# A change to a kernel

A Trainium2 kernel in Tile. Each change is traced through the code before it is run; then its result is given, and at the end why.

## The inputs

From the reference program:

~~~python
D_MODEL = 1024
BATCH = 1
SEQ = 256
DEPTH = 2
MEM_LEN = 256
LRU_WIDTH = D_MODEL // 2
LRU_BLOCKS = 8
LRU_BLOCK_DIM = LRU_WIDTH // LRU_BLOCKS
LRU_CONV = 4
LRU_C = 8.0
NSA_HEADS = 8
NSA_KV_HEADS = 2
HEAD_DIM = 64
CMP_LEN = 32
CMP_STRIDE = 16
CMP_HIDDEN = 128
SEL_BLOCK = 64
SEL_TOP = 16
WINDOW = 512
NSA_QBLOCK = 64
ROPE_THETA = 500000.0
ROT_DIM = HEAD_DIM // 4
SC_WIDTH = D_MODEL
SC_CONV = 3
XA_HEADS = 4
XA_HEAD_DIM = D_MODEL // XA_HEADS
N_GROUPS = 4
EXPERTS_PER_GROUP = 4
N_EXPERTS = N_GROUPS * EXPERTS_PER_GROUP
TOP_K = 2
D_EXPERT = D_MODEL // 2
EPS = 1e-6
NEG = -1e30
FORCE = 1e9
N_EVEN = (DEPTH + 1) // 2
N_ODD = DEPTH // 2
MIX_WIDTH = LRU_WIDTH + NSA_HEADS * HEAD_DIM
EVEN_SPLITS = (LRU_WIDTH, LRU_WIDTH, NSA_HEADS * HEAD_DIM) + (NSA_KV_HEADS * HEAD_DIM,) * 6 + (NSA_HEADS * 3,)
EVEN_PROJ = int(sum(EVEN_SPLITS))
EVEN_OFFSETS = tuple(int(o) for o in np.cumsum(EVEN_SPLITS)[:-1])
kernel_name = 'hybrid_rglru_nsa_shortconv_hmoe'
~~~

The reference program's inputs, by name, type and shape:

~~~text
x: float32 [1, 256, 1024]
mem: float32 [1, 256, 1024]
positions: int32 [1, 256]
norm_mix: float32 [2, 1024]
norm_xattn: float32 [2, 1024]
norm_mem: float32 [2, 1024]
norm_ffn: float32 [2, 1024]
norm_final: float32 [1024]
even_w_in: float32 [1, 1024, 2328]
even_w_out: float32 [1, 1024, 1024]
lru_conv_w: float32 [1, 4, 512]
lru_conv_b: float32 [1, 512]
lru_w_r: float32 [1, 8, 64, 64]
lru_b_r: float32 [1, 512]
lru_w_i: float32 [1, 8, 64, 64]
lru_b_i: float32 [1, 512]
lru_lambda: float32 [1, 512]
nsa_cmp_pos_k: float32 [1, 32, 64]
nsa_cmp_w1_k: float32 [1, 2048, 128]
nsa_cmp_w2_k: float32 [1, 128, 64]
nsa_cmp_pos_v: float32 [1, 32, 64]
nsa_cmp_w1_v: float32 [1, 2048, 128]
nsa_cmp_w2_v: float32 [1, 128, 64]
odd_w_in: float32 [1, 1024, 3072]
odd_conv_w: float32 [1, 3, 1024]
odd_w_out: float32 [1, 1024, 1024]
xa_wq: float32 [2, 1024, 1024]
xa_wk: float32 [2, 1024, 1024]
xa_wv: float32 [2, 1024, 1024]
xa_wo: float32 [2, 1024, 1024]
moe_w_group: float32 [2, 1024, 4]
moe_b_group: float32 [2, 4]
moe_w_expert: float32 [2, 1024, 16]
moe_b_expert: float32 [2, 16]
moe_w_gate: float32 [2, 16, 1024, 512]
moe_w_up: float32 [2, 16, 1024, 512]
moe_w_down: float32 [2, 16, 512, 1024]
~~~

## The kernel

This version passes the check below. Parts that the changes do not touch are left out, as marked.

~~~python
from contextlib import ExitStack, nullcontext
import numpy as np
import concourse.bass as bass
import concourse.tile as tile
from concourse import mybir
from concourse._compat import with_exitstack
F32 = mybir.dt.float32
F32R = mybir.dt.float32r
BF16 = mybir.dt.bfloat16
F16 = mybir.dt.float16
I32 = mybir.dt.int32
AF = mybir.ActivationFunctionType
ALU = mybir.AluOpType
AX = mybir.AxisListType
PSUM = bass.MemoryType.PSUM
D = 1024
T = 256
TT = 2
J = 8
NEG = -1e30
EPS = 1e-6
NE = 16
DE = 512
CAP = 64
NX = 7
SCALE = 1024.0
BREAK = 4
ROWS_PAIRS = 6
C_GELU = 0.7978845608028654
A_GELU = 0.044715
def bits(v, n):
    m, e = np.frexp(v)
    return float(np.ldexp(np.floor(np.ldexp(m, n)), int(e) - n))
def pieces(v, n, count):
    out = []
    for _ in range(count - 1):
        p = bits(v, n)
        out.append(p)
        v -= p
    out.append(float(np.float32(v)))
    return out
TWO_PI = pieces(6.283185307179586476925286766559, 10, 5)
INV_FREQ = [float(v) for v in (500000.0 ** (-np.arange(8) / 8.0)).astype(np.float32)]
@with_exitstack
def hybrid_trunk_kernel(ctx: ExitStack, tc: tile.TileContext, x, mem, positions, norm_mix, norm_xattn,
# ... lines 46 to 51 left out
    V, S, P, G = nc.vector, nc.scalar, nc.tensor, nc.gpsimd
    const = ctx.enter_context(tc.tile_pool(name="const", bufs=1))
    act8 = ctx.enter_context(tc.tile_pool(name="act8", bufs=4))
    kvp = ctx.enter_context(tc.tile_pool(name="kvp", bufs=1))
    spl = ctx.enter_context(tc.tile_pool(name="spl", bufs=3))
    sm = ctx.enter_context(tc.tile_pool(name="sm", bufs=2))
    wpool = ctx.enter_context(tc.tile_pool(name="wpool", bufs=6))
    psum = {t: ctx.enter_context(tc.tile_pool(name="ps" + t, bufs=n, space=PSUM))
            for t, n in (("A", 3), ("B", 2), ("C", 2), ("O", 1))}
    mctx = ExitStack()
    mix = mctx.enter_context(tc.tile_pool(name="mix", bufs=1))
    def bank(tag, name="ps"):
        return psum[tag].tile([128, 512], F32, tag=tag, name=name + tag)
    def busy(w, src, n, pinned=False):
        ps = bank("O", "busy")
        for _ in range(n):
            (mm if pinned else P.matmul)(ps[:, 0:src.free_size()], w, src, start=True, stop=True)
    def b8(name, dt=F32):
        return act8.tile([128, 2048], dt, tag="b8", name=name)
    def x8(shape, name, dt=F32):
        return extra.tile(shape, dt, tag="x", name=name)
    def first(n=4000):
        return tc.high_priority(offset=n)
    def mm(out, w, src, **how):
        tc.keep_in_program_order(P.matmul(out, w, src, **how))
    def behind(ins, other):
        tc.add_manual_dep(ins.ins, other.ins.name,
                          mybir.DependencyInfo(mybir.DependencyClass.NoSync, mybir.DependencyReason.DATA))
    def turn(out, src):
        tc.keep_in_program_order(P.transpose(out, src, ident))
    ones_b = const.tile([128, 128], BF16, name="ones_b")
    V.memset(ones_b, 1.0)
    busy(ones_b, ones_b[:, None, :].to_broadcast([128, 4, 128]), 16)
    h = const.tile([128, TT, D], F32, name="h")
    for tt in range(TT):
        nc.sync.dma_start(h[:, tt, :], x[0, tt * 128:(tt + 1) * 128, :])
    jp = mix.tile([128, 128], I32, name="jp")
    G.iota(jp, pattern=[[1, 128]], base=0, channel_multiplier=-1)
    ident = const.tile([128, 128], F32, name="ident")
    V.tensor_scalar(ident, jp, 0.0, None, op0=ALU.is_equal)
    ident_b = const.tile([128, 128], BF16, name="ident_b")
    V.tensor_copy(ident_b, ident)
    caus_b = mix.tile([128, 128], BF16, name="caus_b")
    V.tensor_scalar(caus_b, jp, 0.0, NEG, op0=ALU.is_gt, op1=ALU.mult)
    upper_b = const.tile([128, 128], BF16, name="upper_b")
    V.tensor_scalar(upper_b, jp, 0.0, None, op0=ALU.is_gt)
    iota64 = const.tile([128, CAP], F32, name="iota64")
    G.iota(iota64, pattern=[[1, CAP]], base=1, channel_multiplier=0, allow_small_or_imprecise_dtypes=True)
    earlier = const.tile([128, 4, 4], F32, name="earlier")
    G.iota(earlier, pattern=[[1, 4], [-1, 4]], base=0, channel_multiplier=0, allow_small_or_imprecise_dtypes=True)
    V.tensor_scalar(earlier, earlier, 0.0, None, op0=ALU.is_gt)
    cm_i = mix.tile([128, TT, 15], F32, name="cm_i")
    G.iota(cm_i, pattern=[[128, TT], [-16, 15]], base=-31, channel_multiplier=1,
           allow_small_or_imprecise_dtypes=True)
    cm01 = mix.tile([128, TT, 15], F32, name="cm01")
    V.tensor_scalar(cm01, cm_i, 0.0, None, op0=ALU.is_ge)
    cmneg = mix.tile([128, TT, 15], F32, name="cmneg")
    V.tensor_scalar(cmneg, cm_i, 0.0, NEG, op0=ALU.is_lt, op1=ALU.mult)
    four_id = const.tile([128, 32], F32, name="four_id")
# ... lines 111 to 113 left out
    mhalf = const.tile([128, 2], F32, name="mhalf")
    V.memset(mhalf, -0.5)
    side = const.tile([128, 2], F32, name="side")
    G.iota(side, pattern=[[127, 2]], base=-63, channel_multiplier=1, allow_small_or_imprecise_dtypes=True)
    V.tensor_scalar(side[:, 0:1], side[:, 0:1], 0.0, None, op0=ALU.is_le)
    V.tensor_scalar(side[:, 1:2], side[:, 1:2], 127.0, None, op0=ALU.is_gt)
    pnum = const.tile([128, 1], F32, name="pnum")
    G.iota(pnum, pattern=[[0, 1]], base=0, channel_multiplier=1, allow_small_or_imprecise_dtypes=True)
    dram = ctx.enter_context(tc.tile_pool(name="rows_of", bufs=1, space=bass.MemoryType.DRAM))
    Yd = [dram.tile([2 * T, D], F32, name=f"yd{l}") for l in range(2)]
    def clear_rows():
        z = mix.tile([128, D], F32, name="zero", tag="Pu", bufs=2)
        G.memset(z, 0.0)
        for l in range(2):
            for c in range(4):
                nc.gpsimd.dma_start(Yd[l][c * 128:(c + 1) * 128, :], z)
    gains = {}
    def load_gain(nm, src, l):
        t = const.tile([128, J], F32, name=f"{nm}{l}")
        nc.sync.dma_start(t, src[l].rearrange("(p j) -> p j", j=J))
        gains[nm, l] = t
    rows = mix.tile([104, 128], F32, name="rows")
# ... lines 136 to 150 left out
    def load_router(l, mp):
        t = mp.tile([128, J, 32], F32, name=f"wr{l}", tag="s2", bufs=3)
# ... lines 153 to 156 left out
        b = const.tile([128, 20], F32, name=f"rb{l}")
# ... lines 158 to 163 left out
    def square_sum(src, acc, eng, junk=None):
        if junk is None:
            junk = spl.tile([128, 512], BF16, name="junk" + eng, tag="hi" if eng == "S" else "lo")
        if eng == "S":
            S.activation(junk, src, AF.Square, accum_out=acc)
        else:
            V.scalar_tensor_tensor(junk, src, 1.0, src, op0=ALU.mult, op1=ALU.mult, accum_out=acc)
    def sumsq(src, engs="SV"):
        ss = sm.tile([128, 2, TT], F32, name="ss")
        for tt in range(TT):
            for half in range(2):
                square_sum(src[:, tt, half * 512:(half + 1) * 512], ss[:, half, tt:tt + 1], engs[half])
        return ss
    ss_of_h = []
    def h_add(tt, half, ps, ss=None):
        hs = h[:, tt, half * 512:(half + 1) * 512]
        V.tensor_add(hs, hs, ps)
        if ss is not None:
            square_sum(hs, ss[:, half, tt:tt + 1], "S", ps)
    def new_ss():
        ss = sm.tile([128, 2, TT], F32, name="ss2")
        ss_of_h.append(ss)
        return ss
    def rstd_of(ss, tt=None, rs=None, after=None):
        ms = sm.tile([128, TT], F32, name="ms")
        if rs is None:
            rs = sm.tile([128, TT], F32, name="rs")
        c = slice(0, TT) if tt is None else slice(tt, tt + 1)
        total = V.tensor_add(ms[:, c], ss[:, 0, c], ss[:, 1, c])
        if after is not None:
            behind(total, after)
        V.tensor_scalar(ms[:, c], ms[:, c], 1.0 / D, EPS, op0=ALU.mult, op1=ALU.add)
        G.tensor_tensor(rs[:, c], ms[:, c], mhalf[:, c], op=ALU.pow)
        return rs
    def halves(t):
        return [t[:, tt, :] for tt in range(TT)]
# ... lines 200 to 204 left out
        hi = b8(name + "h", F32R).rearrange("p (j t) -> p j t", j=J)
        lo = b8(name + "l", F32R).rearrange("p (j t) -> p j t", j=J)
# ... lines 207 to 218 left out
    def wtile(shape, name="w"):
        return wpool.tile(shape, F32, tag="w", name=name)
    def load_cols(w2d, c0, n, jlo, jn):
        t = wtile([128, jn, n])
        nc.sync.dma_start(t, w2d.rearrange("(p j) n -> p j n", j=J)[:, jlo:jlo + jn, c0:c0 + n])
        return t
    def load_blk(w2d, c0, n, klo, kn):
        t = wtile([128, kn, n])
        nc.sync.dma_start(t, w2d.rearrange("(k p) n -> p k n", p=128)[:, klo:klo + kn, c0:c0 + n])
        return t
    def split(t):
        a, n = t.shape[1], t.shape[2]
        hi = spl.tile([128, a, n], F32R, tag="hi", name="hi")
        lo = spl.tile([128, a, n], F32R, tag="lo", name="lo")
        S.copy(hi, t)
        V.tensor_sub(lo, t, hi.bitcast(F32))
        return hi, lo
    def unit_splits(t):
        if isinstance(t, list):
            return t
        n = t.shape[2]
        per = 1024 // n
        out = []
        for s0 in range(0, t.shape[1], per):
            hi, lo = split(t[:, s0:s0 + per, :])
            out += [(hi[:, jj], lo[:, jj]) for jj in range(per)]
        return out
    def proj_T(loads, xh, xl, ps):
        for load, k0 in loads:
            parts = unit_splits(load())
            for tt in range(TT):
                sl = slice(tt * 128, (tt + 1) * 128)
                for jj, (hi, lo) in enumerate(parts):
                    k = k0 + jj
                    P.matmul(ps[tt], xh[:, k, sl], hi, start=(k == 0), stop=False)
                    P.matmul(ps[tt], xh[:, k, sl], lo, start=False, stop=False)
                    P.matmul(ps[tt], xl[:, k, sl], hi, start=False, stop=(k == J - 1))
            yield
    def proj_F(loads, xh, xl, ps):
        for load, k0 in loads:
# ... lines 259 to 262 left out
            for js in groups:
                for b in range(nf // 2):
                    for low in range(2):
                        for f in (2 * b, 2 * b + 1):
                            o, fs = ps[b][:, f % 2, :], slice(f * 128, (f + 1) * 128)
                            for jj in js:
                                (hi, lo), k = parts[jj], k0 + jj
                                if low:
                                    P.matmul(o, lo[:, fs], xh[:, k, :], start=False, stop=(k == J - 1),
                                             skip_group_check=True)
                                else:
                                    P.matmul(o, hi[:, fs], xh[:, k, :], start=(k == 0 and f % 2 == 0), stop=False,
                                             skip_group_check=True)
                                    P.matmul(o, hi[:, fs], xl[:, k, :], start=False, stop=False,
                                             skip_group_check=True)
            yield
    def col_loads(w2d, c0, n=512):
        if n == 256:
            return [(lambda: load_cols(w2d, c0, n, 0, 8), 0)]
        return [(lambda j0=j0: load_cols(w2d, c0, n, j0, 4), j0) for j0 in (0, 4)]
    def blk_loads(w2d, c0):
        return [(lambda k0=k0: load_blk(w2d, c0, 512, k0, 4), k0) for k0 in (0, 4)]
    def gen_F(w2d, c0, n, xh, xl, use, loads=None):
        ps = [bank("A", "F").rearrange("p (f t) -> p f t", f=2) for _ in range(n // 256)]
        for last, _ in enumerate(proj_F(loads or col_loads(w2d, c0, n), xh, xl, ps)):
            if last == (0 if n == 256 else 1):
                for i, b in enumerate(ps):
                    use(i, b)
            yield
    def gen_T(loads, xh, xl, use):
        ps = [bank("A", "T") for _ in range(TT)]
        for last, _ in enumerate(proj_T(loads, xh, xl, ps)):
            if last == 1:
                for tt in range(TT):
                    use(tt, ps[tt])
            yield
    def run(gen, n=10 ** 6):
        for _ in range(n):
            if next(gen, 0) == 0:
                return
    kv_tiles = {}
    rs_mem = const.tile([128, TT], F32, name="rs_mem")
    def gen_kv(l):
        m = kvp.tile([128, 2048], F32, tag="VM", name=f"mem{l}").rearrange("p (t d) -> p t d", t=TT)
# ... lines 307 to 312 left out
        KT = kvp.tile([128, J, T], F32, tag="KT", name="KT")
        for half in range(2):
            def use(i, b):
                S.copy(KT[:, half * 4 + 2 * i:half * 4 + 2 * i + 2, :], b)
            yield from gen_F(xa_wk[l], half * 512, 512, mh, ml, use)
        VM = kvp.tile([128, TT, D], F32, tag="VM", name="VM")
        kv_tiles[l] = KT, VM
        for half in range(2):
            def use(tt, b):
                S.copy(VM[:, tt, half * 512:(half + 1) * 512], b)
            yield from gen_T(col_loads(xa_wv[l], half * 512), mh, ml, use)
    def out_proj(loads_of, xh, xl, first_half_done=None):
        ss = new_ss()
        for half in range(2):
            def use(tt, b):
                if half and tt and first_half_done:
                    first_half_done()
                h_add(tt, half, b, ss)
            run(gen_T(loads_of(half), xh, xl, use))
    def cross_attn(l, kv, n_before, n_mid, first_half_done):
# ... lines 333 to 337 left out
            def use(i, b):
                S.copy(qT[:, half * 4 + 2 * i:half * 4 + 2 * i + 2, :], b)
            run(gen_F(xa_wq[l], half * 512, 512, xh, xl, use))
        run(kv, n_mid)
        KT, VM = kv_tiles[l]
        Pt = x8([128, TT, 4, T], "Pt")
        PT = x8([128, 2, 4, T], "PT")
        scale = 1.0 / 16.0
        units = [(tt, hp) for tt in range(TT) for hp in range(2)]
        sco = {}
        def score(u):
            tt, hp = units[u]
            s = sco[u] = bank("B", "s").rearrange("p (h m) -> p h m", h=2)
            for hh in range(2):
                hd = 2 * hp + hh
                for k in range(2):
                    P.matmul(s[:, hh, :], qT[:, 2 * hd + k, tt * 128:(tt + 1) * 128], KT[:, 2 * hd + k, :],
                             start=(k == 0), stop=(k == 1))
        with first():
            score(0)
            score(1)
            for u, (tt, hp) in enumerate(units):
                s = sco.pop(u)
                mx = sm.tile([128, 2], F32, name="xmx")
                V.tensor_reduce(mx, s, axis=AX.X, op=ALU.max)
                nm = sm.tile([128, 2], F32, name="xnm")
                V.tensor_scalar(nm, mx, -scale, None, op0=ALU.mult)
                su = sm.tile([128, 2], F32, name="xsu")
                for hh in range(2):
                    S.activation(Pt[:, tt, 2 * hp + hh, :], s[:, hh, :], AF.Exp, bias=nm[:, hh:hh + 1],
                                 scale=scale, accum_out=su[:, hh:hh + 1])
                rc = sm.tile([128, 2], F32, name="xrc")
                V.reciprocal(rc, su)
                for hh in range(2):
                    pv = Pt[:, tt, 2 * hp + hh, :]
                    V.tensor_scalar(pv, pv, rc[:, hh:hh + 1], None, op0=ALU.mult)
                if u + 2 < len(units):
                    score(u + 2)
                pt = bank("C", "t").rearrange("p (m h t) -> p m h t", m=2, h=2)
                for hh in range(2):
                    for m in range(2):
                        P.transpose(pt[:, m, hh, :], Pt[:, tt, 2 * hp + hh, m * 128:(m + 1) * 128], ident)
                S.copy(PT[:, :, 2 * hp:2 * hp + 2, tt * 128:(tt + 1) * 128], pt)
        oh = b8("oh", F32R).rearrange("p (f t) -> p f t", f=J)
        ol = b8("ol", F32R).rearrange("p (f t) -> p f t", f=J)
# ... lines 383 to 392 left out
    def route(mp, l, lp, rs, meanwhile):
        def small(name, *shape):
            return sm.tile([128] + list(shape), F32, name=name, bufs=1)
        NG = 5 * TT
        lo = small("lo", NG, 4)
# ... lines 398 to 401 left out
        scratch = mp.tile([128, 512], F32, name="scratch", tag="s2", bufs=3)
        above, ties = (scratch[:, i * 160:(i + 1) * 160].rearrange("p (g e f) -> p g e f", e=4, f=4) for i in (0, 1))
        V.tensor_tensor(ties, a, b, op=ALU.is_equal)
        V.tensor_mul(ties, ties, earlier[:, None, :, :].to_broadcast([128, NG, 4, 4]))
        V.tensor_tensor(above, a, b, op=ALU.is_gt)
        V.tensor_add(above, above, ties)
        rank = small("rank", NG, 4)
        V.tensor_reduce(rank, above, axis=AX.X, op=ALU.add)
# ... lines 410 to 412 left out
        def experts(x):
            return x.rearrange("p (t g) e -> p t g e", t=TT)[:, :, 1:5, :]
        def group_of(x):
            return x.rearrange("p (t g) e -> p t g e", t=TT)[:, :, 0, :]
        shape = [128, TT, 4, 4]
        gsel = group_of(one)[:, :, :, None].to_broadcast(shape)
        selb = sm.tile([128, TT, NE], BF16, name="selb", bufs=1)
        V.tensor_tensor(selb.rearrange("p t (g e) -> p t g e", g=4), experts(s12), gsel, op=ALU.mult)
        cps = bank("C", "cnt")[:, 0:48].rearrange("p (a e) -> p a e", a=3)
        P.matmul(cps[:, 0, :], upper_b, selb[:, 0, :], start=True, stop=True)
        P.matmul(cps[:, 1, :], ones_b, selb[:, 0, :], start=True, stop=False)
        P.matmul(cps[:, 1, :], upper_b, selb[:, 1, :], start=False, stop=True)
        P.matmul(cps[:, 2, :], ones_b, selb[:, 0, :], start=True, stop=False)
        P.matmul(cps[:, 2, :], ones_b, selb[:, 1, :], start=False, stop=True)
        meanwhile()
        posm = small("posm", TT, NE)
        V.scalar_tensor_tensor(posm, cps[:, 0:2, :], 1.0, selb, op0=ALU.add, op1=ALU.mult)
        over = sm.tile([128, 1], I32, name="over", bufs=1)
        vals = sm.tile([128, TT, NE, 5], BF16, name="vals", bufs=1)
        posm2 = sm.tile([128, TT, NE], F32, name="posm2", bufs=1)
        def rest(after):
            m1, m2 = small("m1", NG), small("m2", NG)
            behind(V.tensor_reduce(m1, lo, axis=AX.X, op=ALU.max), after)
            two, gx = small("two", NG, 4), small("gx", TT, 4)
            G.tensor_sub(two, s12, one)
            t5 = m1.rearrange("p (t g) -> p t g", t=TT)
            G.tensor_sub(gx, group_of(lo), t5[:, :, 0:1].to_broadcast([128, TT, 4]))
            S.activation(gx, gx, AF.Exp)
            second = small("second", NG, 4)
            G.tensor_mul(second, two, lo)
            behind(V.tensor_reduce(m2, second, axis=AX.X, op=ALU.add), after)
            gs = small("gs", TT)
            V.tensor_reduce(gs, gx, axis=AX.X, op=ALU.add)
            V.reciprocal(gs, gs)
            G.tensor_sub(m2, m2, m1)
            S.activation(m2, m2, AF.Exp)
            wa, wb = small("wa", NG), small("wb", NG)
            V.tensor_scalar(wa, m2, 1.0, None, op0=ALU.add)
            V.reciprocal(wa, wa)
            w5 = wa.rearrange("p (t g) -> p t g", t=TT)
            G.tensor_mul(w5, w5, gs[:, :, None].to_broadcast([128, TT, 5]))
            G.tensor_mul(wb, wa, m2)
            first_w = small("second", NG, 4)
            G.tensor_mul(first_w, one, wa[:, :, None].to_broadcast([128, NG, 4]))
            G.tensor_mul(two, two, wb[:, :, None].to_broadcast([128, NG, 4]))
            G.tensor_add(two, two, first_w)
            gate = small("gate", TT, NE)
            G.tensor_tensor(gate.rearrange("p t (g e) -> p t g e", g=4), experts(two), gsel, op=ALU.mult)
            left = small("left", TT, NE)
            G.tensor_copy(vals[:, :, :, 0], gate)
            G.tensor_sub(left, gate, vals[:, :, :, 0])
            G.tensor_copy(vals[:, :, :, 1], left)
            G.tensor_sub(vals[:, :, :, 2], left, vals[:, :, :, 1])
            G.tensor_copy(vals[:, :, :, 3], pnum[:, :, None].to_broadcast([128, TT, NE]))
            for tt in range(TT):
                G.tensor_scalar(vals[:, tt, :, 4].rearrange("p (g e) -> p g e", g=4), rank[:, tt * 5 + 1:tt * 5 + 5, :],
                                2.0, float(tt - 8), op0=ALU.mult, op1=ALU.add)
            G.tensor_copy(posm2, posm)
            cmax = small("cmax", 1)
            behind(V.tensor_reduce(cmax, cps[:, 2, :], axis=AX.X, op=ALU.max), after)
            V.tensor_scalar(over, cmax, float(-CAP), None, op0=ALU.add)
        return vals, posm, posm2, over, rest
    def dispatch(mp, l, xs, vals, posm, e0, n, by_rows, x_tag="XgT", late=None):
        Pm = mp.tile([128, TT, n, CAP], F16, name="Pm", tag="s2", bufs=3)
# ... lines 477 to 479 left out
        N = n * CAP
        Xg = [mp.tile([128, J, 128], F32, name="XgT", tag=x_tag) for _ in range(n // 2)]
        per = 512 // N
        def gather(lo, hi):
# ... lines 484 to 489 left out
            for j0, parts in steps:
                for jj in range(per):
                    for tt, part in parts:
                        mm(banks[j0][:, jj, :], xs[part][:, tt, :, j0 + jj], Pm[:, tt].rearrange("p e s -> p (e s)"),
                           start=(jj == 0 and (tt, part) == order[0]), stop=((tt, part) == order[-1]),
                           skip_group_check=True)
            for pi in range(n // 2):
                for j in range(lo, hi):
# ... lines 498 to 504 left out
        pairs = [[X] for X in Xg]
        def rest():
            for pi in range(n // 2):
                ps = bank("C", "pt")
                vp = ps[:, 0:10]
                hot = [Pm[:, tt, 2 * pi:2 * pi + 2, :].rearrange("p e s -> p (e s)") for tt in range(TT)]
                for tt in range(TT):
                    mm(vp, hot[tt], vals[:, tt, e0 + 2 * pi:e0 + 2 * pi + 2, :].rearrange("p e c -> p (e c)"),
                       start=(tt == 0), stop=(tt == TT - 1))
                v2 = sm.tile([128, 2, 5], F32, name="v2")
                V.tensor_tensor(v2, vp.rearrange("p (e c) -> p e c", e=2),
                                side[:, :, None].to_broadcast([128, 2, 5]), op=ALU.mult)
                V.tensor_add(v2[:, 0, :], v2[:, 0, :], v2[:, 1, :])
                gsl = sm.tile([128, 1], F32, name="gslr", tag="gsl" + x_tag, bufs=3 if x_tag == "XgT" else 1)
                V.tensor_reduce(gsl, v2[:, 0, 0:3], axis=AX.X, op=ALU.add)
                if by_rows:
                    row = sm.tile([128, 2], I32, name="row", tag="row" + x_tag, bufs=3 if x_tag == "XgT" else 1)
                    V.scalar_tensor_tensor(v2[:, 1, 0:1], v2[:, 0, 4:5], 128.0, v2[:, 0, 3:4], op0=ALU.mult, op1=ALU.add)
                    if x_tag == "XgT":
                        V.tensor_scalar(row[:, 0:1], v2[:, 1, 0:1], 1024.0, None, op0=ALU.add)
                    else:
                        for nh in range(2):
                            V.tensor_scalar(row[:, nh:nh + 1], v2[:, 1, 0:1], 2.0, 2048.0 + nh, op0=ALU.mult, op1=ALU.add)
                    pairs[pi] += [row, gsl]
                    continue
                for tt in range(TT):
                    mm(ps[:, 256 + tt * 128:256 + (tt + 1) * 128], hot[tt], ident_b, start=True, stop=True)
                PT = mp.tile([128, T], F32R, name="PT", tag="XgO")
                V.tensor_copy(PT, ps[:, 256:512])
                pairs[pi] += [PT, gsl]
        gather(0, J)
        return pairs, rest
    DOWN = [(0, D, j, 1) for j in range(4)]
    DOWN_EACH = [(0, D, j, 2) for j in (0, 2)]
    DOWN_LAST = [(c0, 512, j, 2) for c0 in (0, 512) for j in (0, 2)]
    DOWN_ROWS = [(c0, 512, j, 1) for c0 in (0, 512) for j in range(4)]
    def way_of(n):
        return (2, DOWN) if n == 0 else (2, DOWN_LAST) if n == NE // 2 - 1 else (4, DOWN_EACH)
    def pair_chunks(l, e0, step, down):
        parts = []
        for w3 in (moe_w_gate[l], moe_w_up[l]):
            parts.append([((step, DE, False), w3[e0:e0 + 2].rearrange("e (p j) f -> p e j f", j=J)[:, :, j0:j0 + step, :])
                          for j0 in range(0, J, step)])
        w3 = moe_w_down[l][e0:e0 + 2].rearrange("e (p j) n -> p e j n", j=4)
        parts.append([((jn, cn, cn < D), w3[:, :, j0:j0 + jn, c0:c0 + cn]) for c0, cn, j0, jn in down])
        return parts
    def chunks_in_turn(l):
        for e in range(0, NE, 2):
            yield from sum(pair_chunks(l, e, 1, DOWN_ROWS), [])
    def chunks_ahead(l):
        down = []
        for n in range(NE // 2):
            gate, up, next_down = pair_chunks(l, 2 * n, *way_of(n))
            yield from down + gate + up if n == BREAK else gate + down + up
            down = next_down
        yield from down
    class Stream:
        def __init__(self, chunks, ring, held=2):
            self.chunks, self.ring, self.n, self.free, self.ready, self.sizes = list(chunks), ring, 0, len(ring), [], []
            self.place, self.end = 0, len(self.chunks) - held
            self.fill()
        def release(self):
            self.end = len(self.chunks)
            self.fill()
        def load(self):
            self.free += self.sizes.pop(0)
            self.fill()
        def fill(self):
            while self.n < self.end:
                (rows_, cols, half_rows), src = self.chunks[self.n]
                size = 2 if rows_ * cols == 2048 else 1
                if size > self.free:
                    return
                self.n += 1
                self.free -= size
                self.sizes.append(size)
                self.ready.append(self.each(rows_, cols, src) if size == 2 else self.both(rows_, cols, src, half_rows))
        def slot(self):
            self.place += 1
            return self.ring[(self.place - 1) % len(self.ring)]
        def each(self, rows_, cols, src):
            out = []
            for i in range(2):
                slot = self.slot()
                n = rows_ // len(slot)
                tiles = []
                for part, (pool, tag) in enumerate(slot):
                    t = pool.tile([128, n, cols], F32, tag=tag, name="we")
                    nc.sync.dma_start(t, src[:, i, part * n:(part + 1) * n, :])
                    tiles.append(t)
                out.append((n, tiles))
            return lambda i, jj: out[i][1][jj // out[i][0]][:, jj % out[i][0]]
        def both(self, rows_, cols, src, half_rows):
            slot = self.slot()
            if len(slot) == 1:
                (pool, tag), = slot
                t = pool.tile([128, 2, rows_, cols], F32, tag=tag, name="we")
# ... lines 602 to 608 left out
            for i, (pool, tag) in enumerate(slot):
                t = pool.tile([128, rows_, cols], F32, tag=tag, name="we")
# ... lines 611 to 613 left out
        def take(self):
            return self.ready.pop(0)
    class Direct:
        def __init__(self, chunks, pool):
            self.chunks, self.pool = chunks, pool
        def take(self):
            _, src = next(self.chunks)
            out = []
            for i in range(2):
                t = self.pool.tile([128, 1, 512], F32, tag="s2", name="wov", bufs=3)
                G.dma_start(t, src[:, i])
                out.append(t)
            return lambda i, jj: out[i][:, jj]
        def load(self):
            pass
    def expert_pair(mp, l, stream, pair, step, cuts, by_rows, ss=None, rest=None, start=False, hold=False):
        XgT = pair[0]
        acc = {}
        for nm in "gu":
            acc[nm] = bank("A", "e" + nm)
            for j0 in range(0, J, step):
                with first() if rest and start else nullcontext():
                    ws = stream.take()
                    for jj in range(step):
                        j = j0 + jj
                        for i in range(2):
                            mm(acc[nm][i * 64:(i + 1) * 64, :], XgT[:, j, i * 64:(i + 1) * 64], ws(i, jj),
                               start=(j == 0), stop=(j == J - 1))
                    stream.load()
                    if rest and nm == ("u" if start else "g") and j0 + step == J // 2:
                        rest()
                        rest = None
                if j0 + step in ((J // 2, J) if nm == "g" else (J // 2, J - step) if ss is not None else ()):
                    yield
        PT, gsl = pair[1:]
        hs = mp.tile([128, DE], F32, name="hs", tag="s2", bufs=3)
        S.activation(hs, acc["g"], AF.Tanh, scale=0.5)
        V.scalar_tensor_tensor(hs, hs, 1.0, acc["g"], op0=ALU.add, op1=ALU.mult)
        V.scalar_tensor_tensor(hs, hs, 0.5, acc["u"], op0=ALU.mult, op1=ALU.mult)
        yield
        hp = bank("C", "h").rearrange("p (j s) -> p j s", j=4)
        h4 = hs.rearrange("p (f j) -> p f j", j=4)
        for j in range(4):
            turn(hp[:, j, :], h4[:, :, j])
        hT = mp.tile([128, 4, 128], F32, name="hT", tag="s2", bufs=3)
        S.copy(hT, hp)
        yield
        py = [bank("B", "ey") for _ in range(2)] if cuts is DOWN_ROWS else [bank("A", "ey"), bank("O", "ey")]
        def down(nh, j, i, w):
            mm(py[nh][i * 64:(i + 1) * 64, :], hT[:, j, i * 64:(i + 1) * 64], w, start=(j == 0), stop=(j == 3))
        def back_by_rows(nh):
            if cuts is DOWN_ROWS:
                y = mp.tile([128, 512], F32, name="yo", tag="s2", bufs=3)
                S.activation(y, py[nh], AF.Copy, scale=gsl)
                G.indirect_dma_start(out=Yd[l].rearrange("r (h n) -> (r h) n", h=2),
                                     out_offset=bass.IndirectOffsetOnAxis(ap=PT[:, nh:nh + 1], axis=0), in_=y,
                                     in_offset=None, bounds_check=4 * T - 1, oob_is_err=False)
                return
            if nh == 0:
                rows_.append(mp.tile([128, D], F32, name="y", bufs=1))
                S.activation(rows_[0][:, 0:512], py[nh], AF.Copy, scale=gsl)
                return
            V.tensor_scalar(rows_[0][:, 512:D], py[nh], gsl, None, op0=ALU.mult)
            G.indirect_dma_start(out=Yd[l], out_offset=bass.IndirectOffsetOnAxis(ap=PT[:, 0:1], axis=0), in_=rows_[0],
                                 in_offset=None, bounds_check=2 * T - 1, oob_is_err=False)
        rows_ = []
        def out_of_psum(nh):
            if by_rows:
                return back_by_rows(nh)
            if nh == 0:
                rows_.append(mp.tile([128, D], F32R, name="yh", tag="y", bufs=1))
            yh = rows_[0][:, nh * 512:(nh + 1) * 512]
            yl = mp.tile([128, 512], F32R, name="yl", tag="s2", bufs=3)
            S.activation(yh, py[nh], AF.Copy, scale=gsl)
            low = V.scalar_tensor_tensor(yl, py[nh], gsl, yh.bitcast(F32), op0=ALU.mult, op1=ALU.subtract)
            if ss is not None:
                tc.keep_in_program_order(low)
            back.append((nh, yh, yl))
        def to_tokens():
            nh, yh, yl = back.pop(0)
            for tt in range(TT):
                po = bank("B" if ss is None or nh == 0 else "A", "po")
                ts_ = slice(tt * 128, (tt + 1) * 128)
                mm(po, PT[:, ts_], yh, start=True, stop=False)
                mm(po, PT[:, ts_], yl, start=False, stop=True)
                if ss is None:
                    h_add(tt, nh, po)
                else:
                    sums.append((tt, nh, po))
        def last_sums():
            for tt, nh, po in sums:
                h_add(tt, nh, po, ss)
        back, sums = [], []
        for c0, cn, j0, jn in cuts:
# ... lines 708 to 712 left out
                        down(nh, j0 + jj, i, ws(i, jj)[:, nh * 512 - c0:nh * 512 - c0 + 512])
            stream.load()
            if hold and j0 == 0:
                yield
            if j0 + jn == 4:
                if back:
                    to_tokens()
# ... lines 720 to 724 left out
            if back:
                yield
        last_sums()
    scaled = []
    def scale_half(s, tt, after=None):
        with first():
            if tt == 0:
                s[:] = [sm.tile([128, TT], F32, name=nm) for nm in ("rs", "rsx")]
                s.append(act8.tile([128, 2, TT, D], F16, tag="b8", name="xs"))
            rs, rsx, xsb = s[:3]
            rstd_of(ss_of_h[-1], tt, rs, after)
            V.tensor_scalar(rsx[:, tt:tt + 1], rs[:, tt:tt + 1], SCALE, None, op0=ALU.mult)
            s.append(S.activation(xsb[:, 0, tt, :], h[:, tt, :], AF.Copy, scale=rsx[:, tt:tt + 1]))
    def moe(l, ring, fill=None, n_fill=0):
        with ExitStack() as mctx:
            mp = mctx.enter_context(tc.tile_pool(name=f"moe{l}", bufs=1, reuse_waits="tile"))
            with first():
                load_router(l, mp)
            if fill is not None:
                run(fill, n_fill)
            stream = Stream(chunks_ahead(l), ring)
            with first():
                rs, rsx, xsb, high0 = scaled[:4]
                xsh, xsl = xsb[:, 0], xsb[:, 1]
                low = V.scalar_tensor_tensor(xsl[:, 0, :], h[:, 0, :], rsx[:, 0:1], xsh[:, 0, :],
                                             op0=ALU.mult, op1=ALU.subtract)
                tc.keep_in_program_order(low)
                scale_half(scaled, 1, low)
                hT = [mp.tile([128, TT, 4, 128], F32, name="hTr", tag=t) for t in ("XgT", "XgO")]
                lg = bank("C", "lg")[:, 0:T].rearrange("p (t n) -> p t n", t=TT)
                lp = bank("C", "lp")[:, 0:2 * 32].rearrange("p (t e) -> p t e", t=TT)
                lgT = mp.tile([128, TT, 128], F32, name="lgT", tag="s2", bufs=3)
                def transposed(tt, half):
                    ps = bank("B", "n")
                    for k in range(4):
                        P.transpose(ps[:, k * 128:(k + 1) * 128],
                                    h[:, tt, (4 * half + k) * 128:(4 * half + k + 1) * 128], ident)
                    copied = (S.copy if half else V.tensor_copy)(hT[half][:, tt].rearrange("p k t -> p (k t)"), ps)
                    if half and tt:
                        behind(copied, high0)
                    for k in range(4):
                        mm(lg[k * 32:(k + 1) * 32, tt, :], wr[l][:, 4 * half + k, :], hT[half][:, tt, k, :],
                           start=(half == 0 and tt == 0), stop=(half == 1), skip_group_check=True)
                def by_token(tt):
                    copied = V.tensor_copy(lgT[:, tt, :], lg[:, tt, :])
                    if tt:
                        behind(copied, low)
                    mm(lp[:, tt, :], lgT[:, tt, :], four_id, start=True, stop=True)
                for half in range(2):
                    for tt in range(TT):
                        if half and tt:
                            busy(ident, h[:, 0, 0:256], 2, True)
                        transposed(tt, half)
# ... lines 778 to 781 left out
                def low_part(half):
                    c = slice(half * 512, (half + 1) * 512)
                    tc.keep_in_program_order(
                        V.scalar_tensor_tensor(xsl[:, 1, c], h[:, 1, c], rsx[:, 1:2], xsh[:, 1, c],
                                               op0=ALU.mult, op1=ALU.subtract))
                xs = [xsb[:, i].rearrange("p t (a j) -> p t a j", j=J) for i in range(2)]
                vals, posm, posm2, over, gates = route(mp, l, lp, rs, lambda: low_part(0))
            def overflow():
                n_over = nc.values_load(over[0:1, 0:1])
                with tc.If(n_over > 0):
                    with tc.For_i(0, 3, 1):
                        V.tensor_scalar(posm2, posm2, float(-CAP), None, op0=ALU.add)
                        rest = Direct(chunks_in_turn(l), mp)
                        for e in range(0, NE, 2):
                            pairs, last_part = dispatch(mp, l, xs, vals, posm2, e, 2, True, "XgO")
                            last_part()
                            run(expert_pair(mp, l, rest, pairs[0], 1, DOWN_ROWS, True))
            def get_rows():
                yrs = [wtile([128, TT, D], "yr") for _ in range(2)]
                for r, yr in enumerate(yrs):
                    for tt in range(TT):
                        nc.sync.dma_start(yr[:, tt, :], Yd[l][r * T + tt * 128:r * T + (tt + 1) * 128, :])
                return yrs
            def experts():
                for n in range(NE // 2):
                    with first() if n == 0 else nullcontext():
                        (pair,), last_part = dispatch(mp, l, xs, vals, posm, 2 * n, 2, n < ROWS_PAIRS,
                                                      late=None if n else (lambda: low_part(1), gates))
                    if n == BREAK:
                        last_part()
                    last = n == NE // 2 - 1
                    yield expert_pair(mp, l, stream, pair, *way_of(n), n < ROWS_PAIRS,
                                      new_ss() if last else None, None if n == BREAK else last_part, n == 0, n == BREAK - 1)
            pairs = experts()
# ... lines 816 to 849 left out
    def even_mixer(kv_fill):
        w = even_w_in[0]
        load_gain("mix", norm_mix, 0)
        xh, xl = norm_T(h, rstd_of(sumsq(h)), gains["mix", 0], "x",
                        halves(kvp.tile([128, TT, D], F32, tag="KT", name="xs")))
        Xp = mix.tile([128, 2, 2, 128], F32, name="Xp")
        def use_kc(i, ps):
            for kv in range(2):
                for g in range(2):
                    for par in range(2):
                        (V.tensor_copy if par else S.copy)(Xp[par * 64:(par + 1) * 64, kv, g, :],
                                                           ps[g * 64:(g + 1) * 64, kv, par::2])
        run(gen_F(w, 1536, 256, xh, xl, use_kc))
        wgl = mix.tile([128, J, 24], F32, name="wgl")
        nc.sync.dma_start(wgl, w.rearrange("(p j) n -> p j n", j=J)[:, :, 2304:2328])
        load_rows()
        pos_i = mix.tile([128, TT], I32, name="pos_i")
        nc.sync.dma_start(pos_i, positions[0].rearrange("(t p) -> p t", p=128))
        w2 = {}
        for nm, src in (("k", nsa_cmp_w2_k), ("v", nsa_cmp_w2_v)):
            t = mix.tile([128, 64], F32, name=f"w2{nm}")
            nc.sync.dma_start(t, src[0])
            w2[nm] = t
        kv_tm = mix.tile([128, TT, 512], F32, name="kv_tm")
        run(gen_T(col_loads(w, 1792), xh, xl, lambda tt, b: S.copy(kv_tm[:, tt, :], b)))
        glh = mix.tile([128, J, 24], F32R, name="glh")
        gll = mix.tile([128, J, 24], F32R, name="gll")
# ... lines 877 to 879 left out
        for k in range(J):
            P.matmul(glp, glh[:, k, :], xh[:, k, :], start=(k == 0), stop=False)
            P.matmul(glp, glh[:, k, :], xl[:, k, :], start=False, stop=False)
            P.matmul(glp, gll[:, k, :], xh[:, k, :], start=False, stop=(k == J - 1))
        glT = mix.tile([24, T], F32, name="glT")
        V.tensor_copy(glT, glp)
# ... lines 886 to 895 left out
        pf = mix.tile([128, TT], F32, name="pf", bufs=1)
        V.tensor_copy(pf, pos_i)
        def t16(name):
            return mix.tile([128, TT, 8], F32, name=name, bufs=1)
# ... lines 900 to 904 left out
        def rint(o, i, sc):
            V.tensor_scalar(o, i, sc, magic, op0=ALU.mult, op1=ALU.add)
            V.tensor_scalar(o, o, -magic, None, op0=ALU.add)
# ... lines 908 to 910 left out
        def red(kk, f):
            V.scalar_tensor_tensor(r, kk, -f, r, op0=ALU.mult, op1=ALU.add)
# ... lines 913 to 930 left out
        q_tm = mix.tile([128, TT, 512], F32, name="q_tm", tag="qtm")
        def use_q(tt, b):
            S.copy(q_tm[:, tt, :].rearrange("p (hh g d) -> p g hh d", g=2, hh=4),
                   b.rearrange("p (g hh d) -> p g hh d", g=2, hh=4))
        run(gen_T(col_loads(w, 1024), xh, xl, use_q))
        kcT = mix.tile([128, 2, 15], F32, name="kcT")
        vc = mix.tile([64, 2, 64], F32, name="vc")
        G.memset(kcT, 0.0)
        G.memset(vc, 0.0)
        for kv in range(2):
            Xq = mix.tile([128, 16, 2, 16], F32, name="Xq", tag="Pu", bufs=2)
# ... lines 942 to 954 left out
            four = mix.tile([128, 128], F32, name="four")
            V.tensor_copy(four, parts)
            hp = bank("B", "cp")[:, 0:32]
            P.matmul(hp, four, four_id, start=True, stop=True)
            hp = hp.rearrange("p (g n) -> p g n", g=2)[:, :, 0:15]
            hcT = mix.tile([128, 2, 15], F32, name="hcT")
            t1 = mix.tile([128, 2, 15], F32, name="ht1")
            S.activation(t1, hp, AF.Square)
            V.tensor_scalar(t1, t1, A_GELU, 1.0, op0=ALU.mult, op1=ALU.add)
            V.tensor_mul(t1, t1, hp)
            S.activation(t1, t1, AF.Tanh, scale=C_GELU)
            V.tensor_scalar(t1, t1, 0.5, 0.5, op0=ALU.mult, op1=ALU.add)
            V.tensor_mul(hcT, t1, hp)
            o2 = bank("B", "cp")
            for g in range(2):
# ... lines 970 to 975 left out
        qr = mix.tile([128, TT, 512], F32, name="qr", tag="qr")
        G.tensor_copy(qr.rearrange("p t (h d) -> p (t h) d", d=64)[:, :, 16:],
                      q_tm.rearrange("p t (h d) -> p (t h) d", d=64)[:, :, 16:])
        rt = [mix.tile([128, 8, 8], F32, name=f"rt{i}", bufs=1) for i in range(4)]
        def rope(srcs, dsts, tt, n):
            a, b = srcs
            shp = [128, n, 8]
            c_b = cs[:, tt, None, :].to_broadcast(shp)
            s_b = sn[:, tt, None, :].to_broadcast(shp)
            tl = [t[:, 0:n, :] for t in rt]
            V.tensor_mul(tl[0], a, c_b)
            V.tensor_mul(tl[1], b, s_b)
            V.tensor_mul(tl[2], b, c_b)
            V.tensor_mul(tl[3], a, s_b)
            V.tensor_sub(dsts[0], tl[0], tl[1])
            V.tensor_add(dsts[1], tl[2], tl[3])
        qnT = mix.tile([128, 4, T], F32, name="qnT")
        qrT = mix.tile([128, 4, T], F32, name="qrT")
        kT = mix.tile([128, 2, T], F32, name="kT")
# ... lines 995 to 1011 left out
        gates = mix.tile([128, TT, 8, 3], F32, name="gates")
# ... lines 1013 to 1018 left out
        xlr = mix.tile([128, 4, T + 3], F32, name="xlr", tag="xlr")
# ... lines 1020 to 1022 left out
        on = mix.tile([128, 4, T], F32, name="on")
        Pc = mix.tile([128, 4, 2, 32], F32, name="Pc")
        G.memset(Pc, 0.0)
        for tt in range(TT):
# ... lines 1027 to 1033 left out
            mx = mix.tile([128, 4, 2], F32, name="cmx", bufs=2)
# ... lines 1035 to 1037 left out
            su = mix.tile([128, 4, 2], F32, name="csu", bufs=2)
# ... lines 1039 to 1042 left out
            V.tensor_mul(Pc4, Pc4, cm01[:, tt, None, None, :].to_broadcast([128, 4, 2, 15]))
            pt = bank("C", "pt")[:64, :].rearrange("p (h t) -> p h t", h=4)
            for hh in range(4):
                P.transpose(pt[:, hh, :], Pc[:, hh].rearrange("p g n -> p (g n)"), ident)
            PcT = mix.tile([64, 4, 128], F32, name="PcT", tag="PTu", bufs=2)
# ... lines 1048 to 1050 left out
            N = 128 * (tt + 1)
            units = [(br, h0) for br in range(2) for h0 in range(0, 4, nh)]
            for ui, (br, h0) in enumerate(units):
                Pu = mix.tile([128, 2, nh, N], F32, name="Pu", tag="Pu", bufs=2)
# ... lines 1055 to 1063 left out
                mx = mix.tile([128, 2, nh], F32, name="smx", tag="smx", bufs=2)
                for g in range(2):
                    V.tensor_reduce(mx[:, g, :], ss[g], axis=AX.X, op=ALU.max)
                nm = mix.tile([128, 2, nh], F32, name="snm", tag="snm", bufs=2)
                V.tensor_scalar(nm, mx, -sc, None, op0=ALU.mult)
                su = mix.tile([128, 2, nh], F32, name="ssu", tag="ssu", bufs=2)
# ... lines 1070 to 1076 left out
                for g in range(2):
# ... lines 1078 to 1082 left out
                    PT = mix.tile([128, tt + 1, nh, 128], F32, name="PTu", tag="PTu", bufs=2)
# ... lines 1084 to 1090 left out
        def t4(name):
            return mix.tile([128, 4], F32, name=name, bufs=1)
# ... lines 1093 to 1097 left out
        G.tensor_tensor(y, ee, y, op=ALU.pow)
# ... lines 1099 to 1112 left out
        hb = mix.tile([128, 8], F32, name="hb", bufs=1)
        V.tensor_scalar(hb, RT[:, 20:28], 0.5, None, op0=ALU.mult)
        bd = {}
        for nm, src in (("r", lru_w_r), ("i", lru_w_i)):
            t = mix.tile([128, 4, 128], F32, name=f"bd{nm}")
# ... lines 1118 to 1123 left out
        gel = mix.tile([128, 4, T], F32, name="gel")
        run(gen_F(w, 512, 512, xh, xl, lambda i, b: S.copy(gel[:, 2 * i:2 * i + 2, :], b)))
        xc = mix.tile([128, 4, T], F32, name="xc", tag="qr")
        tr = mix.tile([128, 4, T], F32, name="tr")
        ti = mix.tile([128, 4, T], F32, name="ti")
        rc = mix.tile([128, 4, T], F32, name="rc", tag="qtm")
        tg = mix.tile([128, 4, T], F32, name="tg", tag="xlr")
# ... lines 1131 to 1147 left out
        G.tensor_scalar(tg, tg, A_GELU, 1.0, op0=ALU.mult, op1=ALU.add)
        G.tensor_mul(tg, tg, gel)
        S.activation(tg, tg, AF.Tanh, scale=C_GELU)
        G.tensor_scalar(tg, tg, 1.0, None, op0=ALU.add)
# ... lines 1152 to 1165 left out
        def loads(half):
            c0 = half * 512
            def attn_rows():
                b = wtile([128, 4, 512])
                for g in range(2):
                    nc.sync.dma_start(b[g * 64:(g + 1) * 64], even_w_out[0, 512 + g * 256:768 + g * 256, c0:c0 + 512]
                                      .rearrange("(k d) n -> d k n", d=64))
                return b
            return [(lambda: load_blk(even_w_out[0], c0, 512, 0, 4), 0), (attn_rows, 4)]
        out_proj(loads, yh, yl)
    def odd_mixer(kv, n_before):
# ... lines 1177 to 1180 left out
        def cut_first():
            t = early[0][0]()
            hi, lo = (spl.tile([128, 2, 512], F32R, tag=nm, name=nm) for nm in ("hi", "lo"))
            tc.keep_in_program_order(S.copy(hi, t[:, 0:2]))
            tc.keep_in_program_order(V.tensor_sub(lo, t[:, 0:2], hi.bitcast(F32)))
            cut.extend((hi[:, jj], lo[:, jj]) for jj in range(2))
            hi, lo = split(t[:, 2:4])
            cut.extend((hi[:, jj], lo[:, jj]) for jj in range(2))
            early[0] = (lambda: cut, 0)
        with first():
            xh, xl = norm_T(h, rstd_of(ss_of_h[-1]), gains["mix", 1], "x",
                            [spl.tile([128, D], F32, name="xs", tag=t) for t in ("hi", "lo")], meanwhile=cut_first)
# ... lines 1193 to 1211 left out
            def use_b(i, ps):
                y2 = yc[:, 2 * i:2 * i + 2, :]
                fs = slice(4 * half + 2 * i, 4 * half + 2 * i + 2)
                V.tensor_mul(y2, y2, ps)
                S.copy(yh[:, fs, :], y2)
                V.tensor_sub(yl[:, fs, :], y2, yh[:, fs, :].bitcast(F32))
            run(gen_F(w, c0, 512, xh, xl, use_b))
        out_proj(lambda half: blk_loads(odd_w_out[0], half * 512), yh, yl)
    RT = const.tile([128, 104], F32, name="RT")
# ... lines 1221 to 1223 left out
    extra = ctx.enter_context(tc.tile_pool(name="extra", bufs=NX, reuse_waits="tile"))
# ... lines 1225 to 1239 left out
    gf = extra.tile([128, D], F32, name="gf", tag="x")
# ... lines 1241 to 1252 left out
_INS = ['x', 'mem', 'positions', 'norm_mix', 'norm_xattn', 'norm_mem', 'norm_ffn', 'norm_final', 'even_w_in',
# ... lines 1254 to 1257 left out
_OUTS = [((1, 256, 1024), 'float32')]
def kernel(**inputs):
# ... lines 1260 to 1263 left out
    for name in _INS:
        a = np.ascontiguousarray(inputs[name])
        arrays[f"in_{name}_dram"] = a
        args.append(nc.dram_tensor(f"in_{name}_dram", a.shape, mybir.dt.from_np(a.dtype), kind="ExternalInput").ap())
    for i, (shape, dtype) in enumerate(_OUTS):
        dt = mybir.dt.from_np(np.dtype(dtype))
        args.append(nc.dram_tensor(f"out_{i}_dram", shape, dt, kind="ExternalOutput").ap())
# ... lines 1271 to 1275 left out
~~~

## The check

Each version is built for the chip and then run in the instruction-level simulator with its race detector on. The run must end, and the outputs must be finite and agree with the reference within bounds. A version can fail by a data race, a semaphore race, a deadlock, NaN or inf, wrong values, a read of memory that it has not written, or a refusal by the build. The simulator fills memory that was never written with NaN and refuses most reads of bytes that still belong to an earlier tile. Tile gives a tile its slot at its first write; tiles of one tag take their slots in the order in which the code first writes them, while other ready work may be reordered; a deadlock over slots is found when the kernel is built. The race detector takes semaphore waits and drains, with what follows from them, as order. Queue order serves between TensorE's matmuls and transposes, except in the row-tile case below; on another engine it does not order a compute instruction's write after an earlier compute instruction's read, whatever the distance. It also counts as data races, when nothing orders them, two engines on one PSUM bank and 32-partition quadrant, reads included; two matmuls from different row tiles of one tiling mode into one bank and quadrant; and two Pool instructions in which different Q7 cores both read or both write the same 16 partitions, the cores being counted from each operand's start partition. A wait on an engine's compute instruction covers its earlier compute instructions. Most reads of SBUF or PSUM bytes last written under another tensor's name are refused, padding included.

## Change 1, to the kernel above

~~~diff
--- before.py
+++ after.py
@@ -660,6 +660,10 @@
         yield
         py = [bank("B", "ey") for _ in range(2)] if cuts is DOWN_ROWS else [bank("A", "ey"), bank("O", "ey")]
         def down(nh, j, i, w):
+            if branch and j:
+                behind(P.matmul(py[nh][i * 64:(i + 1) * 64, :], hT[:, j, i * 64:(i + 1) * 64], w, start=False,
+                                stop=(j == 3)), branch.pop())
+                return
             mm(py[nh][i * 64:(i + 1) * 64, :], hT[:, j, i * 64:(i + 1) * 64], w, start=(j == 0), stop=(j == 3))
         def back_by_rows(nh):
             if cuts is DOWN_ROWS:
@@ -725,7 +729,7 @@
             if back:
                 yield
         last_sums()
-    scaled = []
+    scaled, branch = [], []
     def scale_half(s, tt, after=None):
         with first():
             if tt == 0:
@@ -786,6 +790,7 @@
                                                op0=ALU.mult, op1=ALU.subtract))
                 xs = [xsb[:, i].rearrange("p t (a j) -> p t a j", j=J) for i in range(2)]
                 vals, posm, posm2, over, gates = route(mp, l, lp, rs, lambda: low_part(0))
+            marks = []
             def overflow():
                 n_over = nc.values_load(over[0:1, 0:1])
                 with tc.If(n_over > 0):
@@ -796,6 +801,8 @@
                             pairs, last_part = dispatch(mp, l, xs, vals, posm2, e, 2, True, "XgO")
                             last_part()
                             run(expert_pair(mp, l, rest, pairs[0], 1, DOWN_ROWS, True))
+                            marks[:] = [P.matmul(bank("C", "mark")[:, 0:128], ident_b, ident_b, start=True, stop=True)]
+                branch[:] = marks
             def get_rows():
                 yrs = [wtile([128, TT, D], "yr") for _ in range(2)]
                 for r, yr in enumerate(yrs):
~~~

### Trace

1. The hunks in order:
 - `down` gets a path taken when `branch and j`. It issues a bare `P.matmul(... start=False, stop=(j == 3))` on the same slices of `py[nh]`, `hT` and `w`, with `behind(..., branch.pop())`, then returns.
 - `scaled, branch = [], []` adds a list shared by both layers.
 - `marks = []` is created per call of `moe`.
 - Inside the overflow loop, after each expert pair, `marks[:] = [P.matmul(bank("C", "mark")[:, 0:128], ident_b, ident_b, ...)]` writes a new tile of PSUM tag C.
 - After the `tc.If`, `branch[:] = marks`.

2. Names. `branch` is assigned in the enclosing function before any `moe` call runs `down`. Slice assignment mutates it, so no local binding appears. `marks` is bound before `overflow` is called. Both arguments of `behind` are results of `P.matmul`. `behind` uses `.ins`, and engine calls are already passed that way in `behind(V.tensor_reduce(...), after)`. No name is undefined in the printed lines.

3. Trips. The Python loop over e = 0, 2, ..., 14 runs while the `For_i` body is traced. `marks` is replaced eight times and ends with the mark for e = 14. `branch` then has length 1, whether or not the branch is taken at run time. The first later `down` with j > 0 pops it, and all following calls take `mm`. Within the layer-0 overflow `branch` is still empty, so its `down` calls are unchanged.

4. Where does the pop land? The call of `overflow` is in left-out lines of `moe`. `hold` for n = 3 yields after `j0 == 0`, with `DOWN_EACH` giving j = 0,1 then 2,3. If the overflow sits at that break, the popped matmul is pair 3's j = 2. If it sits elsewhere, it is j = 1 of the next pair to run `down`, possibly in layer 1. In each case only one is popped, and by layer 1's overflow the list is empty again if any such `down` ran between.

5. Is the flag right? The old call has `start=(j == 0)`, which is False for every j > 0; the new one writes False and the same `stop`. The value of the product is unchanged.

6. Can the bare matmul slip before its j = 0 or after the read? It lacks `keep_in_program_order`. It writes exactly the bytes that the j = 0 matmul writes, so the tracked write-after-write dependence holds it behind `start=True`, and the next j on the same half is held behind it. The halves i = 0 and i = 1 are partitions 0-63 and 64-127. The Trainium skill's PSUM page makes the zero region a bank times the quadrants written, so the other half's `start` does not clear these bits. Contraction is over all 128 partitions, so no second row tile appears. The evacuation reads `py[nh]`, which makes it a reader of every writer, this one included.

7. Weight slot and `hT`: the bare matmul is an accessor of both tiles, and the release depends on all accessors. A refill of the ring slot therefore still waits for it.

8. The mark's operands: `ident_b` is const BF16 [128,128], written by `V.tensor_copy(ident_b, ident)` early. The output is 128 fp32 columns, 512 bytes, within one bank. TensorE writes PSUM, which is legal. Nothing reads the mark, so no unwritten bytes are met.

9. Does the mark exhaust tag C? It has two slots. Inside the body, `pt` and `h` are used up by the vector ops, `turn` and `S.copy(hT, hp)` before or independently of the mark. The mark's own release needs only its matmul. The next e's C tile can then follow in order. `cps` is read last by `cmax` in `rest`, already traced in pair 0. No wait on a later tile appears.

10. Is the edge across the `If` a cycle? The marker is traced earlier, inside a unit that cannot interleave with outside work. The consumer is outside and later on the same engine. Nothing inside the unit depends on the consumer, as it is traced first. The edge is NoSync, so no semaphore is added and a branch not taken leaves no wait unmet. Queue order supplies it, and correctness does not need it.

11. One residue: how the builder resolves a named target inside a nested block is not printed. Shared `s2` slots already relate instructions inside the overflow to later outside ones, but that does not settle a manual edge.

12. Weighing: no race, stale read or value change was found. The riskiest new access is the unchained accumulating matmul, closed by its write-after-write dependence on the `start=(j == 0)` write. The remaining risk is a build failure or scheduling deadlock from the edge into the branch. The forecast is a pass.

Verdict before the run: it passes the check (chance of passing: 62 in 100).

### Result

The version deadlocked.

~~~text
DeadlockException: Deadlock detected!
Tile vals_7956 (needed by I-8038, InstTensorCopy from kernel.py::466) is waiting for a slot of tag 'vals' (without tag= or offset=, a tile's tag is its name) of pool 'sm' (bufs=1); all of that tag's slots are held by vals_2708.
Tile Pm_3425 (needed by I-3411, BassTileConditionalBlock from kernel.py::796) is waiting for a slot of tag 's2' of pool 'moe0' (bufs=3); only 1 of that tag's slots is held (by hT_3388), but this control-flow block can't start until as many are free as its body uses.
Tile we_5267 (needed by I-5268, InstDMACopy from kernel.py::593) is waiting for a slot of tag 'b8' of pool 'act8' (bufs=4); all of that tag's slots are held by we_3131, we_3225, we_3227, xs_2550.
Tile we_5284 (needed by I-5285, InstDMACopy from kernel.py::593) is waiting for a slot of tag 'KT' of pool 'kvp' (bufs=1); all of that tag's slots are held by we_3133.
Tile we_5286 (needed by I-5287, InstDMACopy from kernel.py::593) is waiting for a slot of tag 'x' of pool 'extra' (bufs=7); all of that tag's slots are held by we_3150, we_3152, we_3164, we_3320, we_3400, we_3402, we_5265.
Tile we_5298 (needed by I-5299, InstDMACopy from kernel.py::593) is waiting for a slot of tag 'VM' of pool 'kvp' (bufs=1); all of that tag's slots are held by we_3162.
Tile we_5323 (needed by I-5324, InstDMACopy from kernel.py::593) is waiting for a slot of tag 'w' of pool 'wpool' (bufs=6); all of that tag's slots are held by we_3255, we_3257, we_3269, we_3271, we_3281, we_3283.
Tile we_5430 (needed by I-5431, InstDMACopy from kernel.py::611) is waiting for a slot of tag 'hi' of pool 'spl' (bufs=3); all of that tag's slots are held by we_3300, we_3304, we_3316.
Tile we_5432 (needed by I-5433, InstDMACopy from kernel.py::611) is waiting for a slot of tag 'lo' of pool 'spl' (bufs=3); all of that tag's slots are held by we_3302, we_3306, we_3318.
If the tiles on a line above must be live at the same time, raise bufs= for their tag or give some of them another tag.
[cut]
~~~

## Trying a fix

The message (cut at its end) says that block I-3411 cannot start until as many `s2` slots of pool `moe0` are free as its body uses, 3 in all, while hT_3388 holds one. The ids place the block just after we_3400 and we_3402, so likely `overflow` is called at pair 3's `if hold and j0 == 0: yield`. Pair 3's j = 2 matmul reads that `hT` and takes the pop: `behind(..., branch.pop())` puts it after the mark inside the block. The block waits for `hT`, and `hT` for the block. Step 10 overlooked slots. Stalled `vals` and weight rings are likely consequences. The edge needs a consumer holding nothing that the block needs. Excluding the held pair moves it to pair 4, whose `hs` and `hT` take `s2` after the block's tiles.

~~~diff
--- before.py
+++ after.py
@@ -661,5 +661,5 @@
         py = [bank("B", "ey") for _ in range(2)] if cuts is DOWN_ROWS else [bank("A", "ey"), bank("O", "ey")]
         def down(nh, j, i, w):
-            if branch and j:
+            if branch and j and not hold:
                 behind(P.matmul(py[nh][i * 64:(i + 1) * 64, :], hT[:, j, i * 64:(i + 1) * 64], w, start=False,
                                 stop=(j == 3)), branch.pop())
~~~

Pair 3's remaining products go back to `mm`, as before the change, so they can release `hT` ahead of the block. Likely pair 4's first j = 1 product takes the edge, and `s2` order already puts its `hT` after the block. Flags, bytes and slot counts stay. The risk left is that a manual edge to an instruction nested in `If` and `For_i` never resolves, which the first deadlock could have hidden; a pass is more likely. Chance of passing: 73 in 100.

The patched version passed the check.

The run confirms that taking the edge off the held pair removes the deadlock, and that an edge to a mark nested in `If` and `For_i` builds; the patched version was not run on a chip. The patch changes the condition only for pair 3's products, so the pass also shows that pair 3 took the pop. The call of `overflow` is on left-out lines, so at which yield of pair 3 it falls stays a guess. The patch cures the fault, but gives up the edge that put one product of pair 3 behind the mark. If pair 4 takes the edge, as the try expects, it adds little order, since the `s2` slots already put that pair's `hT` after the block. Giving the held `hT` a tag that the block does not use may not be enough: pair 3's `py[0]` is a `bank("A", "ey")`, and the body takes tag A banks for `acc`.

## Why change 1 failed

The deciding rule, that a conditional block claims its slots before it starts, comes from the message; that a tile's release depends on all its accessors, the trace itself used. Before the change no edge tied the held pair's remaining `down` products to an instruction inside the block. They could therefore run ahead of it and release their tile, although they are traced later.

On a chip. The build stops while the instructions are being ordered, so no program exists and nothing reaches a chip.

The trace in hindsight. Step 10 went wrong: "Nothing inside the unit depends on the consumer, as it is traced first." That counted data dependences only. Step 7 had already noted that the release of `hT` depends on all accessors, and step 4 had named pair 3's j = 2 as the place of the pop if the overflow sits at the break. The two were never joined with `tag="s2", bufs=3`.

Step 9 asked about slots only for PSUM tag C. Its claim that no wait on a later tile appears does not cover the block's other tags. Listing the body's `s2` tiles and then asking which `s2` tile is live at the hold would have shown the cycle.

Step 11 saw the shared `s2` slots but weighed them only as partial evidence on how the builder resolves the named target; the patched version keeps such an edge and builds. Step 12 kept a scheduling deadlock as a residue without following it. The count of eight mark replacements and one surviving mark in step 3 stands.

To carry over. When an added edge makes outside work wait for an instruction inside a Tile conditional block, list every slot the block's body uses. Then count as held every tile written before the block that the body does not use and that is released only after that outside work, and check that each tag still has as many free slots as the body uses.
